# A change to a kernel

A Trainium2 kernel in raw Bass. Each change is traced through the code before it is run; then its result is given, and at the end why.

## The inputs

From the reference program:

~~~python
D_MODEL = 1024
BATCH = 1
SEQ = 512
DEPTH = 2
HEAD_DIM = 64
N_HEADS = 8
N_KV = 2
HPG = N_HEADS // N_KV
ATTN_W = N_HEADS * HEAD_DIM
KV_W = N_KV * HEAD_DIM
CONV_CH = D_MODEL - ATTN_W
CONV_W = 3
D_MIX = ATTN_W + CONV_CH
CMP_BLOCK = 32
CMP_STRIDE = 16
CMP_HIDDEN = 256
SEL_BLOCK = 64
SEL_TOPN = 16
WINDOW = 512
WIN_QBLOCK = 128
SEL_QCHUNK = 64
D_FF = 2816
N_EXPERTS = 8
TOP_K = 2
D_FF_EXPERT = 1408
N_DENSE = (DEPTH + 1) // 2
N_MOE = DEPTH // 2
ALPHA = (2 * DEPTH) ** 0.25
BETA = (8 * DEPTH) ** -0.25
LN_EPS = 1e-5
NEG = -1e30
FORCE = 1e9
SPLIT_WIDTHS = (ATTN_W, KV_W, KV_W, KV_W, KV_W, KV_W, KV_W, 3 * N_HEADS, CONV_CH, CONV_CH, CONV_CH)
D_IN = sum(SPLIT_WIDTHS)
DEPTH_2 = 1
D_RNN = 1024
RNN_BLOCKS = 8
RNN_BLOCK_W = D_RNN // RNN_BLOCKS
CONV_W_2 = 4
LRU_C = 8.0
HEAD_DIM_2 = 128
D_ATTN = N_HEADS * HEAD_DIM_2
ROT_DIM = HEAD_DIM_2 // 4
ROPE_THETA = 500000.0
DILATED_GROUPS = ((128, 1), (512, 4), (2048, 16))
NEG_INF = -1e30
D_IN_2 = sum(IN_WIDTHS)
def setup_inputs(seed=0):
    out = dict(first_inputs(seed))
    for name, value in second_inputs(seed + 1).items():
        if name != "x":
            out[name + "_2"] = value
    return out
def setup_inputs(seed=0):
    import zlib
    import numpy as np
    out = dict(_drawn_inputs(seed))
    spreads = {}
    factors = {'cmp_pos': 3.45,
     'cmp_b1': 8.0,
     'cmp_b2': 7.091,
     'g_norm_2': 8.0,
     'b_mod_2': 6.474,
     'b_gate_2': 42.957,
     'conv_b_2': 8.0,
     'b_a_2': 64.0,
     'b_x_2': 64.0,
     'g_final_2': 8.01}
    for name, (base, spread) in spreads.items():
        noise = np.random.default_rng([zlib.crc32(name.encode()), seed]).standard_normal(out[name].shape)
        drawn = base * np.exp(spread * noise) if base else spread * noise
        out[name] = jnp.asarray(drawn.astype(out[name].dtype))
    for name, factor in factors.items():
        out[name] = (out[name] * factor).astype(out[name].dtype)
    return out
~~~

## The kernel

This version passes the check below. Parts that the changes do not touch are left out, as marked.

~~~python
from contextlib import ExitStack, contextmanager
import numpy as np
import concourse.bass as bass
from concourse import mybir
F32 = mybir.dt.float32
F32R = mybir.dt.float32r
I32 = mybir.dt.int32
U32 = mybir.dt.uint32
ALU = mybir.AluOpType
ACT = mybir.ActivationFunctionType
AX = mybir.AxisListType
P = 128
S = 512
D = 1024
KT = D // P
ST = S // P
DEPTH = 2
HEADS = 8
# ... lines 19 to 35 left out
SCALE2 = HD2 ** -0.5
ROT = 32
RING = 3
PRIMED = 1
C_Q, C_KC, C_VC, C_KS, C_VS, C_KW, C_VW = 0, 512, 640, 768, 896, 1024, 1152
C_GATES = C_VW + KV_W
C_U = C_GATES + 3 * HEADS
C_BG = C_U + CONV_CH
C_CG = C_BG + CONV_CH
K_ID = 0
K_CAUSAL = K_ID + P
# ... lines 47 to 54 stand in the diff
K_ALL = K_STEP + EXPERTS
VECTORS = [("ln_in_g", 8), ("ln_in_b", 8), ("ln1_g", 16), ("ln1_b", 16), ("ln2_g", 16), ("ln2_b", 16),
           ("cmp_b1", 8), ("conv_w", 24), ("b2dup", DEPTH),
           ("g_norm_2", 8), ("b_mod_2", 24), ("b_gate_2", 16), ("conv_w_2", 32),
# ... lines 59 to 91 left out
N_PART = 2 * PT + KT
# ... lines 93 to 103 left out
def granule_order():
    order = [("gu", 0, GU0, i) for i in range(4)]
# ... lines 106 to 110 left out
    return order
ORDER = granule_order()
# ... lines 113 to 115 left out
M_GATES = 6
M_V = 9
B2_X = BASE_2
B2_Z = B2_X + KT
# ... lines 120 to 128 stand in the diff
    j = np.arange(P)[None, :]
    t[:, K_ID:K_ID + P] = (p == j)
    t[:, K_CAUSAL:K_CAUSAL + P] = np.where(j <= p, 0.0, NEG)
    for i in range(ST):
        ends = np.arange(NCMP)[None, :] * 16 + 31
        t[:, K_CMP + i * NCMP:K_CMP + (i + 1) * NCMP] = np.where(ends <= i * P + p, 0.0, NEG)
    t[:, K_VALID] = (p[:, 0] >= 31)
    dist = p + (S - P) - np.arange(S)[None, :]
# ... lines 137 to 148 stand in the diff
    t[:, K_STEP:] = P * e[None, :]
    return t
class Lane:
    def __init__(self, eng, sem):
        self.eng, self.sem, self.n, self.turn = eng, sem, 0, 0
    def step(self, ins):
        ins.then_inc(self.sem, 1)
        self.n += 1
    def settle(self):
        self.eng.wait_ge(self.sem, self.turn + self.n)
    @contextmanager
    def loop(self, count, per):
        with self.eng.Fori(0, count) as i:
            before, outer = self.n, self.turn
            self.turn = outer + i * per
            yield i
            assert self.n == before + per, (self.n - before, per)
            self.turn = outer
        self.n = before + per * count
def build(nc, a, out):
    with ExitStack() as ctx:
        def sb(name, shape, dt=F32, stack=ctx):
            return stack.enter_context(nc.sbuf_tensor(name, shape, dt))
        def sem(name):
            return ctx.enter_context(nc.semaphore(name))
        def at(name, shape, place, dt=F32):
            return nc.alloc_sbuf_tensor_at(name, shape, dt, offset=place)
        bank = [ctx.enter_context(nc.psum_tensor(f"bank{b}", [P, 512], F32)) for b in range(8)]
# ... lines 177 to 181 left out
        cst = sb("cst", [P, K_ALL])
        par = sb("par", [P, 3 * P])
        at_h = nc.sbuf_base
        H = sb("H", [P, KT, S])
        at_hh = nc.sbuf_base
        HH = sb("HH", [P, KT, S], F32R)
        at_hl = nc.sbuf_base
        HL = sb("HL", [P, KT, S], F32R)
        mean_w = sb("mean_w", [P, P])
        eps = sb("eps", [P, 2])
        sq = sb("sq", [P, 2, S])
# ... lines 193 to 196 left out
        ident = cst[:, K_ID:K_ID + P]
# ... lines 198 to 201 left out
        with ExitStack() as s:
# ... lines 203 to 223 left out
            with ExitStack() as s2:
# ... lines 225 to 228 left out
                Z = sb("Z", [P, 2, 2], stack=s2)
# ... lines 230 to 271 left out
        before = at("before", [P, ST + 1, EXPERTS], small + 2688)
# ... lines 273 to 291 left out
        with ExitStack() as s:
            with ExitStack() as s2:
                XC = sb("XC", [P, KT, S], stack=s2)
                IX = sb("IX", [P, KT, S], stack=s2)
                R = sb("R", [P, KT, S], stack=s2)
                M = sb("M", [P, KT, S], stack=s2)
            with ExitStack() as s2:
                GH = sb("GH", [P, KT, S], F32R, stack=s2)
                RH = sb("RH", [P, KT, S], F32R, stack=s2)
                RL = sb("RL", [P, KT, S], F32R, stack=s2)
# ... lines 302 to 307 stand in the diff
                with ExitStack() as s3:
                    lt = sb("lt", [P, 2, S], stack=s3)
                    la2 = sb("la2", [P, S], stack=s3)
                s2.enter_context(nc.sbuf_tensor("wa_place", [P, 2 * KT * P + S + 4], F32))
# ... lines 312 to 316 left out
            t2 = sb("t2", [P, 2, S], stack=s)
            cosT = sb("cosT", [ROT, S], stack=s)
            sinT = sb("sinT", [ROT, S], stack=s)
            with ExitStack() as s2:
                posi = sb("posi", [P, S], I32, stack=s2)
                ang = sb("ang", [ROT, S], stack=s2)
# ... lines 323 to 335 stand in the diff
                oz = sb("oz", [P, S], stack=s2)
            with ExitStack() as s2:
                ZS = sb("ZS", [P, KT, S], stack=s2)
        with ExitStack() as s:
            y_tok = sb("y_tok", [P, ST, D], stack=s)
        sem_cst = sem("constants_landed")
        sem_stage = sem("vectors_landed")
# ... lines 343 to 345 left out
        weights_split = sem("weights_split")
        tile_done = sem("tile_done")
        bank_free = [sem(f"bank_free{b}") for b in range(RING)]
# ... lines 349 to 448 left out
        zs_ready = sem("zs_ready")
        u2_ready = sem("u2_ready")
        u2h_ready = sem("u2h_ready")
# ... lines 452 to 459 stand in the diff
        m2_ready = sem("max2_ready")
        e2_ready = sem("exp2_ready")
        p2_ready = sem("p2_ready")
        t2_done = sem("t2_done")
        pt2_ready = sem("pt2_ready")
        pv2_done = sem("pv2_done")
# ... lines 466 to 469 left out
        def col(name, k):
            c = WHERE[name] + k
            return par[:, c:c + 1]
        def slab(w, c):
            return w[:, c:c + P].rearrange("(k p) n -> p k n", p=P)
        def taken(eng, n):
            eng.wait_ge(bank_free[n % RING], n // RING + 1)
        def take(ins, n):
            ins.then_inc(bank_free[n % RING], 1)
        @block.sync
        def _(sp):
            def load(n, src, kt=KT):
                if not isinstance(n, int) or n >= RING:
                    sp.wait_ge(weights_split, n - (RING - 1))
                sp.dma_start(raw[slot][:, 0:kt, :], src).then_inc(raw_landed[slot], 16)
            def granule(g, owner):
                kind, s, j, i = ORDER[g]
# ... lines 487 to 489 left out
                if kind == "gu":
                    c, w = GU_AT[j], GU_COLS[j]
                    half = KT // 2
                    src = a["moe_wg" if i < 2 else "moe_wu"][0, owner, :, c:c + w] \
                        .rearrange("o (k p) n -> p (o k) n", p=P)[:, half * (i % 2):half * (i % 2) + half, :]
                    dst = raw_m[slot][:, 0:half * w].rearrange("p (k n) -> p k n", n=w)
                else:
                    k = min(2, PT - 2 * i)
                    src = a["moe_wd"][0, owner, 2 * i * P:(2 * i + k) * P, :].rearrange("o (k p) n -> p (o k) n", p=P)
# ... lines 499 to 531 left out
            sp.dma_start(cst[:, :], a["consts"]).then_inc(sem_cst, 16)
            sp.dma_start(x_tok[:, :, :], a["x"].rearrange("b (t p) d -> p (b t) d", p=P)).then_inc(sem_x, 16)
            for l in range(DEPTH):
                w = a["w_in"][l]
                order = [C_KC, C_VC] + [C_Q + P * t for t in range(4)] + [C_GATES, C_KS, C_KW, C_VS, C_VW]
# ... lines 537 to 548 left out
                with sp.Fori(0, DENSE_PARTS) as e:
                    for j in range(N_PART):
                        n = BASE_FFN[0] + e * N_PART + j
                        slot = (BASE_FFN[0] + j) % RING
                        if j < 2 * PT:
                            m = j // 2
                            w = a["ffn_wg" if j % 2 == 0 else "ffn_wu"]
                            load(n, w[0].rearrange("(k p) n -> p k n", p=P)[:, :, bass.ds(e * D_PART + m * P, P)])
                        else:
                            m = j - 2 * PT
                            load(n, a["ffn_wd"][0].rearrange("(e k p) n -> e p k n", p=P, k=PT)[
                                bass.ds(e, 1), :, :, m * P:(m + 1) * P].rearrange("o p k n -> (o p) k n"), PT)
            w2 = a["w_in_2"][0]
            order = [(w2, k * P) for k in range(2 * KT)]
            order += [(w2, 5 * D + k * P) for k in range(KT)]
            for k in range(KT):
# ... lines 565 to 572 stand in the diff
                slot = (BASE_2 + k) % RING
                load(BASE_2 + k, slab(w, c))
            for t in range(ST):
                sp.wait_ge(y_ready2, 2 * (t + 1))
# ... lines 577 to 579 left out
        def _(pool):
            def split(n, slot, kt):
                pool.wait_ge(head_done, n + 1)
                pool.tensor_tensor(rest[slot][:, 0:kt, :], raw[slot][:, 0:kt, :], head[slot][:, 0:kt, :],
                                   ALU.subtract).then_inc(weights_split, 1)
# ... lines 585 to 623 left out
        def _(pe):
            def tile(n, hi, lo, kt=KT, cols=S, use=None, ready=None):
                static = n if isinstance(n, int) else use[0]
                slot = static % RING
                pe.wait_ge(weights_split, n + 1)
                if static >= RING:
                    pe.wait_ge(bank_free[slot], static // RING if isinstance(n, int) else use[1])
                last = None
                for k in range(kt):
                    if ready:
                        ready(k)
                    for w, act, first, final in ((head, hi, True, False), (head, lo, False, False),
                                                 (rest, hi, False, True)):
                        last = pe.matmul(bank[slot][:, 0:cols], w[slot][:, k, :], act[:, k, 0:cols],
                                         start=(k == 0 and first), stop=(k == kt - 1 and final))
                last.then_inc(tile_done, 1)
            def together(n0, hi, lo, ready):
# ... lines 641 to 644 left out
                for k in range(KT):
                    ready(k)
                    for n in range(n0, n0 + 2):
# ... lines 648 to 652 left out
                        if k == KT - 1:
                            last.then_inc(tile_done, 1)
            def tiles(n0, count, hi, lo, ready=None):
                done = 0
                if ready:
                    together(n0, hi, lo, ready)
                    done = 2
                turns_ = (count - done) // RING
                if turns_ > 1:
                    with pe.Fori(0, turns_) as i:
                        for j in range(RING):
                            n = n0 + done + j
                            tile(i * RING + n, hi, lo, use=(n, i + n // RING))
                    done += turns_ * RING
                for j in range(done, count):
                    tile(n0 + j, hi, lo)
# ... lines 669 to 676 left out
            def var(L):
                for k in range(KT):
                    pe.wait_ge(sq_ready, KT * L + k + 1)
                    pe.matmul(bank[4][:, :], mean_w[:, :], sq[:, k % 2, :], start=(k == 0),
                              stop=(k == KT - 1)).then_inc(sq_used, 1)
            def mod_columns():
                pe.wait_ge(mod_summed, MOD_CHUNKS)
                for i in range(N_MOD):
# ... lines 685 to 692 stand in the diff
            for r, rows in enumerate(STAGE_ROWS):
                last = pe.transpose(bank[7][:, r * P:r * P + rows], stage[0:rows, r, :], cst[0:rows, K_ID:K_ID + rows])
            last.then_inc(par_T, 1)
            pe.wait_ge(sem_x, 16)
# ... lines 697 to 704 left out
            def mixer(l):
                n0 = BASE_MIX[l]
                tiles(n0, M_GATES, HH, HL, ready=lambda k: pe.wait_ge(hl_ready, KT * 2 * l + k + 1))
# ... lines 708 to 788 left out
                def piece(t, v):
                    for z in range(3 * v, 3 * v + 3):
                        j, k = z // KT, z % KT
                        n = n0 + 3 * t + j
                        slot = n % RING
                        if k == 0:
                            pe.wait_ge(weights_split, n + 1)
                            pe.wait_ge(bank_free[slot], n // RING)
                        for w, x in ((head, HH), (head, HL), (rest, HH)):
                            last = pe.matmul(bank[slot][:, :], w[slot][:, k, :], x[:, k, :],
                                             start=(k == 0 and w is head and x is HH),
                                             stop=(k == KT - 1 and w is rest))
                        if k == KT - 1:
                            last.then_inc(tile_done, 1)
                def turn(s):
                    t, v = s // 8, s % 8
                    pe.wait_ge(ps_ready, s0 + s + 1)
                    if s >= 1:
                        pe.wait_ge(pts_ready, s0 + s)
                        pe.wait_ge(ptw_ready, s0 + s)
                    if s == 0 or (v == 5 and t < 3):
                        pe.wait_ge(tc_ready, 4 * l + t + (1 if s == 0 else 2))
                    for r in range(2):
                        for k in range(v // 2 + 1):
                            last = pe.transpose(bank[5 + r][:, k * P:(k + 1) * P],
                                                Psw[:, s % 2, r, k * P:(k + 1) * P], ident)
                    last.then_inc(t_done, 1)
                def values(s):
                    t, i, b = s // 8, s % 8 // 2, s % 2
                    pe.wait_ge(pts_ready, s0 + s + 1)
                    pe.wait_ge(ptw_ready, s0 + s + 1)
                    if s % 8 == 0:
                        pe.wait_ge(tc_ready, 4 * l + t + 1)
                        if t + l >= 1:
                            pe.wait_ge(ol_ready, 4 * l + t)
                        for r in range(2):
                            pe.matmul(bank[7][HD * r:HD * r + HD, :], VC[:, t // 2, :],
                                      PTc[:, ST * r:ST * r + ST, :].rearrange("p i q -> p (i q)"),
                                      start=True, stop=False)
                    for k in range(i + 1):
                        for r in range(2):
                            last = pe.matmul(bank[7][HD * r:HD * r + HD, i * P:(i + 1) * P],
                                             V[:, b, k, (t // 2) * HD:(t // 2) * HD + HD], PTsw[:, s % 2, r, k, :],
                                             start=False, stop=(s % 8 == 7 and k == i))
                    last.then_inc(pv_done, 1)
# ... lines 834 to 922 left out
                def turn(q, static, src, chunks):
                    if static >= 2:
                        pe.wait_ge(turn_rest, q - 1)
                    for c in range(chunks):
                        last = pe.transpose(bank[4 + static % 2][:, c * P:(c + 1) * P], src(c), ident)
                    last.then_inc(turn_done, 1)
# ... lines 929 to 975 left out
            def tokens_mixed():
                pe.wait_ge(ys_ready, PRIMED + 2 * SLOTS)
                for t in range(ST):
                    pe.wait_ge(norm_ready, t + 1)
                    for k in CHUNKS:
                        ins = pe.transpose(bank[k][:, t * P:(t + 1) * P], H_tok[:, t, k * P:(k + 1) * P], ident)
                        if t == ST - 1:
                            ins.then_inc(norm_T, 1)
# ... lines 984 to 999 left out
            together(B2_X, HH, HL, lambda k: pe.wait_ge(hl_ready, 3 * KT + k + 1))
            lru_gates(0)
            for k in range(2, KT):
                tile(B2_X + k, HH, HL)
                lru_gates(k - 1)
            lru_gates(KT - 1)
            tiles(B2_Z, 2 * KT, HH, HL)
            for k in range(KT):
# ... lines 1008 to 1073 stand in the diff
            for t in range(ST):
                for b in range(2):
                    q = 2 * t + b
                    pe.wait_ge(xn_ready, 6 * KT)
# ... lines 1078 to 1084 left out
        def _(act):
            lane = Lane(act, act_step)
            for primed in (ys_ready,):
                act.sem_inc(primed, PRIMED)
            act.sem_inc(y_stored, 32)
# ... lines 1090 to 1106 left out
            def make_head(n, kt=KT, use=None):
                static = n if use is None else use[0]
                slot = static % RING
                landed = 16 * (static // RING + 1) if use is None else use[1]
                act.wait_ge(raw_landed[slot], landed)
                if static >= RING:
                    act.wait_ge(tile_done, n - (RING - 1))
                act.activation(head[slot][:, 0:kt, :], raw[slot][:, 0:kt, :], ACT.Copy).then_inc(head_done, 1)
            def heads_ahead(first, count):
                for n in range(first + 2, first + count + 2):
                    if n < N_ALL:
                        make_head(n)
# ... lines 1119 to 1127 left out
            def layer_norm(L, g, b, row, split_=True):
                squares(L, lambda k: act.wait_ge(d_ready, KT * L + k + 1))
                root(L, 0)
                for k in range(KT):
                    act.wait_ge(xn_ready, KT * L + k + 1)
                    act.activation(H[:, k, :], H[:, k, :], ACT.Identity, bias=col(b, row + k),
                                   scale=col(g, row + k)).then_inc(h_ready, 1)
# ... lines 1135 to 1143 left out
                def turned(q, b, dst, chunks):
                    act.wait_ge(turn_done, q + 1)
                    act.activation(dst, bank[4 + b][:, 0:chunks * P].rearrange("p (c n) -> p c n", n=P), ACT.Copy) \
                       .then_inc(turn_head, 1)
# ... lines 1148 to 1259 left out
                def values(b):
                    n = n0 + M_V + b
                    heads_ahead(n, 1)
                    act.wait_ge(tile_done, n + 1)
                    take(act.activation(VT[:, b, :], bank[n % RING][:, :], ACT.Copy), n)
# ... lines 1265 to 1290 left out
                def exps(s):
                    w = (s % 8 // 2 + 1) * P
                    act.wait_ge(max_ready, 2 * (s0 + s + 1))
                    if s >= 2:
                        act.wait_ge(t_done, s0 + s - 1)
                    for r in range(2):
                        act.activation(Psw[:, s % 2, r, 0:w], bank[3 + r][:, 0:w], ACT.Exp,
                                       bias=nb[:, s % 2, r:r + 1], accum_out=Z[:, s % 2, r:r + 1]).then_inc(exp_ready, 1)
                def head_out(t):
                    act.wait_ge(pv_done, s0 + 8 * t + 8)
                    act.activation(MH[:, t, :], bank[7][:, :], ACT.Copy).then_inc(oh_ready, 1)
# ... lines 1302 to 1380 left out
            for k in range(KT):
                act.wait_ge(xn_ready, 4 * KT + k + 1)
                act.activation(HH[:, k, :], t2[:, k % 2, :], ACT.Identity, bias=mod[:, k:k + 1],
                               scale=modg[:, k:k + 1]).then_inc(hh_ready, 1)
# ... lines 1385 to 1404 left out
            def silu_z(k):
                n = B2_Z + k
                heads_ahead(n, 1)
                act.wait_ge(tile_done, n + 1)
                take(act.activation(ZS[:, k, :], bank[n % RING][:, :], ACT.Silu), n)
            for k in range(KT):
                act.wait_ge(ix_ready, k + 1)
                act.activation(XC[:, k, :], R[:, k, :], ACT.Exp, scale=lamc[:, 6, k:k + 1]).then_inc(decay_ready, 1)
# ... lines 1413 to 1423 left out
            for k in range(KT):
                n = B2_ZA + k
                heads_ahead(n, 1)
                act.wait_ge(tile_done, n + 1)
                act.wait_ge(hr_ready, k + 1)
                take(act.activation(XC[:, k, :], bank[n % RING][:, :], ACT.Silu), n)
                act.wait_ge(u2_ready, k + 1)
                act.activation(RH[:, k, :], t2[:, k % 2, :], ACT.Copy).then_inc(u2h_ready, 1)
            act.wait_ge(u2l_ready, KT)
            for k in range(KT):
                n = B2_RNN + 2 * k
                heads_ahead(n, 1)
                act.wait_ge(tile_done, n + 1)
                if k >= 2:
                    taken(act, n + 1 - 4)
# ... lines 1439 to 1485 stand in the diff
                t, b = q // 2, q % 2
                act.wait_ge(y_T, q + 1)
                act.activation(y_tok[:, t, b * S:(b + 1) * S], bank[5 + b][:, :], ACT.Copy).then_inc(y_ready2, 1)
        @block.vector
        def _(dve):
            lane = Lane(dve, vec_step)
            def step(ins):
                lane.step(ins)
                lane.settle()
            for primed in (u_ready,):
                dve.sem_inc(primed, PRIMED)
            dve.memset(mean_w[:, :], 1.0 / D).then_inc(setup_done, 1)
# ... lines 1498 to 1506 left out
            def summed(k):
                if k == 0:
                    return
                ins = dve.tensor_tensor(rstd[:, :], H[:, 0, :] if k == 1 else rstd[:, :], H[:, k, :], ALU.add)
                if k == KT - 1:
                    ins.then_inc(sum_ready, 1)
                else:
                    step(ins)
            def mod_chunk(c):
# ... lines 1516 to 1518 left out
                for k in range(1, KT):
                    ins = dve.scalar_tensor_tensor(out=out, in0=mod_raw[c % RING][:, k, :], scalar=c_act[:, k:k + 1],
# ... lines 1521 to 1523 left out
                ins.then_inc(mod_summed, 1)
# ... lines 1525 to 1753 left out
                def turned(q, b, dst, own, chunks):
                    dve.wait_ge(turn_head, q + 1)
                    dve.tensor_tensor(dst, bank[4 + b][:, 0:chunks * P].rearrange("p (c n) -> p c n", n=P), own,
                                      ALU.subtract).then_inc(turn_rest, 1)
# ... lines 1758 to 1945 left out
            for k in range(KT):
# ... lines 1947 to 1949 left out
                for i in (1, 2, 3):
                    ins = dve.scalar_tensor_tensor(out=XC[:, k, :], in0=xpad[:, i:i + S], scalar=w[i],
# ... lines 1952 to 1954 left out
                ins.then_inc(xc_ready, 1)
# ... lines 1956 to 1965 left out
            def gated_state(k):
                taken(dve, B2_Z + k)
                if k >= 2:
                    dve.wait_ge(u2l_ready, k - 1)
                dve.tensor_tensor(t2[:, k % 2, :], R[:, k, :], ZS[:, k, :], ALU.mult).then_inc(u2_ready, 1)
                dve.wait_ge(u2h_ready, k + 1)
                dve.tensor_tensor(RL[:, k, :], t2[:, k % 2, :], RH[:, k, :], ALU.subtract).then_inc(u2l_ready, 1)
# ... lines 1973 to 1982 left out
            gated_state(KT - 1)
            for k in range(KT):
                n = B2_RNN + 2 * k
                taken(dve, n)
# ... lines 1987 to 2033 stand in the diff
            for k in range(KT):
                n = B2_O + k
                dve.wait_ge(tile_done, n + 1)
                take(dve.scalar_tensor_tensor(out=H[:, k, :], in0=bank[n % RING][:, :],
# ... lines 2038 to 2048 left out
def kernel(**inputs):
# ... lines 2050 to 2053 left out
    for name in _INS + ["consts"]:
        v = constant_table() if name == "consts" else np.ascontiguousarray(inputs[name])
        arrays[f"in_{name}_dram"] = v
        args[name] = nc.dram_tensor(f"in_{name}_dram", v.shape, mybir.dt.from_np(v.dtype),
                                    kind="ExternalInput").ap()
# ... lines 2059 to 2062 left out
~~~

## The check

Each version is built for the chip and then run in the instruction-level simulator with its race detector on. The run must end, and the outputs must be finite and agree with the reference within bounds. A version can fail by a data race, a semaphore race, a deadlock, NaN or inf, wrong values, a read of memory that it has not written, or a refusal by the build. The simulator fills memory that was never written with NaN and refuses most reads of bytes that still belong to an earlier tile.

## Change 1, to the kernel above

~~~diff
--- before.py
+++ after.py
@@ -47,8 +47,7 @@
 K_CMP = K_CAUSAL + P
 K_VALID = K_CMP + ST * NCMP
 K_DIL = K_VALID + 1
-K_ROT = K_DIL + S
-K_FREQ = K_ROT + P
+K_FREQ = K_DIL + S
 K_PAIR = K_FREQ + 1
 K_TRI = K_PAIR + EXPERTS * EXPERTS
 K_STEP = K_TRI + P
@@ -120,9 +119,23 @@
 B2_ZA = B2_Z + KT
 B2_RNN = B2_ZA + KT
 B2_HEAD = B2_RNN + 2 * KT
-B2_ATT = B2_HEAD + 3 * HEADS
-B2_O = B2_ATT + 2 * KT
+B2_TAIL = B2_HEAD + 3 * HEADS
+GATE_AHEAD = 4
+def tail_order():
+    order = [("gate", k) for k in range(GATE_AHEAD)]
+    for k in range(KT):
+        order.append(("att", k))
+        if k + GATE_AHEAD < KT:
+            order.append(("gate", k + GATE_AHEAD))
+    return order
+TAIL = tail_order()
+B2_GATE = [B2_TAIL + TAIL.index(("gate", k)) for k in range(KT)]
+B2_ATT = [B2_TAIL + TAIL.index(("att", k)) for k in range(KT)]
+B2_O = B2_TAIL + 2 * KT
 N_ALL = B2_O + KT
+STEPS2 = HEADS * ST
+FILL = 6
+HALF_TURN = [(i + ROT // 2) % ROT for i in range(ROT)]
 def constant_table():
     t = np.zeros((P, K_ALL), np.float32)
     p = np.arange(P)[:, None]
@@ -137,12 +150,8 @@
     count = ((dist >= 0) & (dist <= 128)).astype(np.float64) + ((dist >= 0) & (dist % 4 == 0)) \
         + ((dist >= 0) & (dist % 16 == 0))
     t[:, K_DIL:K_DIL + S] = np.where(count > 0, np.log(np.maximum(count, 1)) / SCALE2, NEG)
-    half = ROT // 2
-    for i in range(half):
-        t[i + half, K_ROT + i] = -1.0
-        t[i, K_ROT + i + half] = 1.0
     freq = np.float32(500000.0) ** (-np.arange(0, ROT, 2, dtype=np.float32) / np.float32(ROT))
-    t[:ROT, K_FREQ] = np.concatenate([freq, freq])
+    t[:ROT, K_FREQ] = np.concatenate([freq, -freq])
     e = np.arange(EXPERTS)
     t[:, K_PAIR:K_TRI] = (e[None, :] < e[:, None]).astype(np.float32).reshape(1, -1)
     t[:, K_TRI:K_STEP] = (p < j)
@@ -302,6 +311,8 @@
                 GL = sb("GL", [P, KT, S], F32R, stack=s2)
             s.enter_context(nc.sbuf_tensor("three_places", [P, 3 * KT, S], F32))
             with ExitStack() as s2:
+                GS = sb("GS", [P, GATE_AHEAD, S], stack=s2)
+            with ExitStack() as s2:
                 with ExitStack() as s3:
                     WA = sb("WA", [P, 2, KT, P], stack=s3)
                     xpad = sb("xpad", [P, 3 + S], stack=s3)
@@ -323,13 +334,12 @@
                 turns = sb("turns", [ROT, S], I32, stack=s2)
                 turnf = sb("turnf", [ROT, S], stack=s2)
             with ExitStack() as s2:
-                qh = sb("qh", [P, S], stack=s2)
-                kh = sb("kh", [P, S], stack=s2)
+                qh = sb("qh", [P, 2, S], stack=s2)
+                kh = sb("kh", [P, 2, S], stack=s2)
                 vh = sb("vh", [P, S], stack=s2)
-                V2 = sb("V2", [P, ST, P], stack=s2)
+                V2 = sb("V2", [P, 2, ST, P], stack=s2)
                 P2 = sb("P2", [P, 2, S], stack=s2)
                 PT2 = sb("PT2", [P, ST, P], stack=s2)
-                m2 = sb("m2", [P, 2], stack=s2)
                 n2 = sb("n2", [P, 2], stack=s2)
                 z2 = sb("z2", [P, 2], stack=s2)
                 r2 = sb("r2", [P, 2], stack=s2)
@@ -452,8 +462,7 @@
         u2l_ready = sem("u2l_ready")
         ang_ready = sem("angles_ready")
         tab_ready = sem("tables_ready")
-        rot_done = sem("rotation_done")
-        rope_ready = sem("rope_ready")
+        qk_taken = sem("qk_taken")
         v2_done = sem("v2_done")
         v2_ready = sem("v2_ready")
         s2_done = sem("scores2_done")
@@ -565,8 +574,7 @@
                 order += [(w2, 6 * D + k * P), (a["w_out_rnn_2"][0], k * P)]
             for h in range(HEADS):
                 order += [(w2, 2 * D + h * P), (w2, 3 * D + h * P), (w2, 4 * D + h * P)]
-            for k in range(KT):
-                order += [(w2, 7 * D + k * P), (a["w_out_attn_2"][0], k * P)]
+            order += [(w2, 7 * D + k * P) if kind == "gate" else (a["w_out_attn_2"][0], k * P) for kind, k in TAIL]
             order += [(a["w_o_2"][0], k * P) for k in range(KT)]
             assert len(order) == N_ALL - BASE_2
             for k, (w, c) in enumerate(order):
@@ -685,8 +693,6 @@
                     last = pe.matmul(bank[5][:, i:i + 1], mod_sum[:, i * P:(i + 1) * P], ones[:, 0:1],
                                      start=True, stop=True)
                 last.then_inc(mod_done, 1)
-            for primed in (pv2_done,):
-                pe.sem_inc(primed, PRIMED)
             pe.wait_ge(sem_cst, 16)
             pe.wait_ge(sem_stage, 16 * STAGED)
             pe.wait_ge(setup_done, 4)
@@ -1008,66 +1014,79 @@
                 tile(B2_RNN + 2 * k, HH, HL)
                 pe.wait_ge(u2l_ready, KT)
                 tile(B2_RNN + 2 * k + 1, RH, RL)
-            def attend(h, last=False):
-                def piece(v):
-                    for z in range(3 * v, 3 * v + 3) if not last else ():
-                        j, k = z // KT, z % KT
-                        n = B2_HEAD + 3 + j
+            def attention2():
+                fillers = [B2_HEAD + 3 + j for j in range(3 * (HEADS - 1))] + B2_GATE[0:3]
+                filled = [0]
+                def fill(count):
+                    for z in range(filled[0], min(filled[0] + count, len(fillers) * KT)):
+                        n, k = fillers[z // KT], z % KT
                         slot = n % RING
                         if k == 0:
-                            pe.wait_ge(weights_split, 3 * h + n + 1)
-                            pe.wait_ge(bank_free[slot], h + n // RING)
+                            pe.wait_ge(weights_split, n + 1)
+                            pe.wait_ge(bank_free[slot], n // RING)
                         for w, x in ((head, HH), (head, HL), (rest, HH)):
                             ins = pe.matmul(bank[slot][:, :], w[slot][:, k, :], x[:, k, :],
                                             start=(k == 0 and w is head and x is HH),
                                             stop=(k == KT - 1 and w is rest))
                         if k == KT - 1:
                             ins.then_inc(tile_done, 1)
-                for j, src in ((0, qh), (1, kh)):
-                    pe.wait_ge(bank_free[(B2_HEAD + j) % RING], h + (B2_HEAD + j) // RING + 1)
-                    if j == 1:
-                        pe.wait_ge(u2_ready, KT + h)
-                    pe.matmul(bank[3 + j][:, :], cst[:, K_ROT:K_ROT + P], src[:, :], start=True,
-                              stop=True).then_inc(rot_done, 1)
-                pe.wait_ge(bank_free[(B2_HEAD + 2) % RING], h + (B2_HEAD + 2) // RING + 1)
-                for t in range(ST):
-                    ins = pe.transpose(bank[5][:, t * P:(t + 1) * P], vh[:, t * P:(t + 1) * P], ident)
-                ins.then_inc(v2_done, 1)
-                piece(0)
-                pe.wait_ge(rope_ready, 2 * h + 2)
-                def scores2(i):
+                    filled[0] += count
+                def values_turned(h):
+                    taken(pe, B2_HEAD + 3 * h + 2)
+                    if h >= 2:
+                        pe.wait_ge(u2_ready, KT + h - 1)
+                    for t in range(ST):
+                        ins = pe.transpose(bank[3 + h % 2][:, t * P:(t + 1) * P], vh[:, t * P:(t + 1) * P], ident)
+                    ins.then_inc(v2_done, 1)
+                def scores2(s):
+                    h, i = s // ST, s % ST
                     w = (i + 1) * P
-                    if i >= 2:
-                        pe.wait_ge(e2_ready, 4 * h + i - 1)
-                    pe.matmul(bank[6 + i % 2][:, 0:w], qh[:, i * P:w], kh[:, 0:w], start=True, stop=False)
-                    pe.matmul(bank[6 + i % 2][:, 0:w], ident, cst[:, K_DIL + (3 - i) * P:K_DIL + S], start=False,
-                              stop=True).then_inc(s2_done, 1)
-                scores2(0)
-                pe.wait_ge(v2_ready, h + 1)
-                for i in range(ST):
-                    if i < ST - 1:
-                        scores2(i + 1)
-                        piece(2 * i + 1)
-                    pe.wait_ge(p2_ready, 4 * h + i + 1)
-                    if i >= 1:
-                        pe.wait_ge(pt2_ready, 4 * h + i)
+                    if i == 0:
+                        taken(pe, B2_HEAD + 3 * h)
+                        taken(pe, B2_HEAD + 3 * h + 1)
+                    if s >= 2:
+                        pe.wait_ge(m2_ready, s - 1)
+                    pe.matmul(bank[6 + s % 2][:, 0:w], qh[:, h % 2, i * P:w], kh[:, h % 2, 0:w], start=True, stop=True) \
+                      .then_inc(s2_done, 1)
+                def turn(s):
+                    pe.wait_ge(p2_ready, s + 1)
+                    if s >= 1:
+                        pe.wait_ge(pt2_ready, s)
+                    for k in range(s % ST + 1):
+                        ins = pe.transpose(bank[5][:, k * P:(k + 1) * P], P2[:, s % 2, k * P:(k + 1) * P], ident)
+                    ins.then_inc(t2_done, 1)
+                def values(s):
+                    h, i = s // ST, s % ST
+                    pe.wait_ge(pt2_ready, s + 1)
+                    if i == 0:
+                        pe.wait_ge(v2_ready, h + 1)
                     for k in range(i + 1):
-                        ins = pe.transpose(bank[5][:, k * P:(k + 1) * P], P2[:, i % 2, k * P:(k + 1) * P], ident)
-                    ins.then_inc(t2_done, 1)
-                    piece(min(2 * i + 2, 7))
-                    pe.wait_ge(pt2_ready, 4 * h + i + 1)
-                    for k in range(i + 1):
-                        ins = pe.matmul(bank[4][:, i * P:(i + 1) * P], V2[:, k, :], PT2[:, k, :],
+                        ins = pe.matmul(bank[3 + h % 2][:, i * P:(i + 1) * P], V2[:, h % 2, k, :], PT2[:, k, :],
                                         start=(k == 0), stop=(k == i))
                     ins.then_inc(pv2_done, 1)
-            tiles(B2_HEAD, 3, HH, HL)
-            with pe.Fori(0, HEADS - 1) as h:
-                attend(h)
-            attend(HEADS - 1, last=True)
-            for k in range(KT):
-                tile(B2_ATT + 2 * k, HH, HL)
-                pe.wait_ge(u2l_ready, 2 * KT)
-                tile(B2_ATT + 2 * k + 1, RH, RL)
+                for j in range(3):
+                    tile(B2_HEAD + j, HH, HL)
+                fill(FILL // 2)
+                values_turned(0)
+                fill(FILL // 2)
+                scores2(0)
+                for s in range(STEPS2):
+                    fill(FILL // 3)
+                    if s + 1 < STEPS2:
+                        scores2(s + 1)
+                    fill(FILL // 3)
+                    if s % ST == 3 and s + 1 < STEPS2:
+                        values_turned(s // ST + 1)
+                    turn(s)
+                    fill(FILL // 3)
+                    values(s)
+            attention2()
+            for kind, k in TAIL[3:]:
+                if kind == "gate":
+                    tile(B2_GATE[k], HH, HL)
+                else:
+                    pe.wait_ge(u2l_ready, 2 * KT)
+                    tile(B2_ATT[k], RH, RL)
             pe.wait_ge(u2l_ready, 3 * KT)
             tiles(B2_O, KT, GH, GL)
             var(5)
@@ -1439,47 +1458,81 @@
                 take(act.activation(t2[:, k % 2, :], bank[n % RING][:, :], ACT.Sigmoid, bias=col("b_gate_2", k)), n)
                 heads_ahead(n + 1, 1)
             make_head(B2_HEAD + 2)
-            def attend(h, last=False):
-                for j, o in enumerate((qh, kh, vh)):
-                    n = B2_HEAD + j
-                    act.wait_ge(tile_done, h * 3 + n + 1)
-                    take(act.activation(o[:, :], bank[n % RING][:, :], ACT.Copy), n)
-                for j in range(2 if last else 3):
-                    n = B2_HEAD + 3 + j
-                    make_head(h * 3 + n, use=(n, 16 * h + 16 * (n // RING + 1)))
-                def turned(i):
-                    act.wait_ge(t2_done, 4 * h + i + 1)
-                    act.wait_ge(pv2_done, PRIMED + 4 * h + i)
+            def attention2():
+                def taken_in(h, j):
+                    n = B2_HEAD + 3 * h + j
+                    act.wait_ge(tile_done, n + 1)
+                    if j == 2:
+                        if h >= 1:
+                            act.wait_ge(v2_done, h)
+                        take(act.activation(vh[:, :], bank[n % RING][:, :], ACT.Copy), n)
+                    else:
+                        if h >= 2:
+                            act.wait_ge(s2_done, ST * (h - 1))
+                        act.activation((qh, kh)[j][:, h % 2, :], bank[n % RING][:, :], ACT.Copy).then_inc(qk_taken, 1)
+                    make_head(n + 3)
+                def gate_in(k):
+                    n = B2_GATE[k]
+                    take(act.activation(GS[:, k % GATE_AHEAD, :], bank[n % RING][:, :], ACT.Sigmoid,
+                                        bias=col("b_gate_2", KT + k)), n)
+                def exps(s):
+                    w = (s % ST + 1) * P
+                    act.wait_ge(m2_ready, s + 1)
+                    act.activation(P2[:, s % 2, 0:w], P2[:, s % 2, 0:w], ACT.Exp, bias=n2[:, s % 2:s % 2 + 1],
+                                   scale=-1.0, accum_out=z2[:, s % 2:s % 2 + 1]).then_inc(e2_ready, 1)
+                def turned(s):
+                    i = s % ST
+                    act.wait_ge(t2_done, s + 1)
+                    if s >= 1:
+                        act.wait_ge(pv2_done, s)
                     act.activation(PT2[:, 0:i + 1, :], bank[5][:, 0:(i + 1) * P].rearrange("p (k q) -> p k q", q=P),
                                    ACT.Copy).then_inc(pt2_ready, 1)
-                for i in range(ST):
-                    w = (i + 1) * P
-                    act.wait_ge(m2_ready, 4 * h + i + 1)
-                    if i >= 2:
-                        act.wait_ge(t2_done, 4 * h + i - 1)
-                    act.activation(P2[:, i % 2, 0:w], bank[6 + i % 2][:, 0:w], ACT.Exp, bias=n2[:, i % 2:i % 2 + 1],
-                                   scale=SCALE2, accum_out=z2[:, i % 2:i % 2 + 1]).then_inc(e2_ready, 1)
-                    if i >= 1:
-                        turned(i - 1)
-                turned(ST - 1)
-                act.wait_ge(u2_ready, h + KT + 1)
-                act.activation(RH[:, bass.ds(h, 1), :].rearrange("p o n -> p (o n)"), oz[:, :], ACT.Copy) \
-                   .then_inc(u2h_ready, 1)
-            with act.Fori(0, HEADS - 1) as h:
-                attend(h)
-            attend(HEADS - 1, last=True)
-            for k in range(KT):
-                n = B2_ATT + 2 * k
-                heads_ahead(n, 1)
-                act.wait_ge(tile_done, n + 1)
-                if k >= 2:
-                    taken(act, n + 1 - 4)
-                take(act.activation(t2[:, k % 2, :], bank[n % RING][:, :], ACT.Sigmoid, bias=col("b_gate_2", KT + k)),
-                     n)
-                heads_ahead(n + 1, 1)
-                act.wait_ge(u2_ready, 2 * KT + k + 1)
-                act.activation(GH[:, k, :], P2[:, k % 2, :], ACT.Copy).then_inc(u2h_ready, 1)
-            heads_ahead(B2_O, KT)
+                def head_out(h):
+                    act.wait_ge(u2_ready, h + KT + 1)
+                    act.activation(RH[:, h, :], oz[:, :], ACT.Copy).then_inc(u2h_ready, 1)
+                for j in range(3):
+                    taken_in(0, j)
+                exps(0)
+                for s in range(STEPS2):
+                    h, i = s // ST, s % ST
+                    last = h == HEADS - 1
+                    if i == 0 and not last:
+                        taken_in(h + 1, 0)
+                    if i == 3 and not last:
+                        taken_in(h + 1, 2)
+                    if s + 1 < STEPS2:
+                        exps(s + 1)
+                    if i == 1 and not last:
+                        taken_in(h + 1, 1)
+                    turned(s)
+                    if i == 0 and h >= 1:
+                        head_out(h - 1)
+                    if last and i < 3:
+                        make_head(B2_GATE[i] + 3)
+                    if last and i == 2:
+                        act.wait_ge(tile_done, B2_GATE[1] + 1)
+                        gate_in(0)
+                        gate_in(1)
+                gate_in(2)
+                head_out(HEADS - 1)
+            attention2()
+            for n, (kind, k) in enumerate(TAIL):
+                n += B2_TAIL
+                if n < B2_GATE[3]:
+                    continue
+                if kind == "gate":
+                    act.wait_ge(tile_done, n + 1)
+                    if k >= GATE_AHEAD:
+                        taken(act, B2_ATT[k - GATE_AHEAD])
+                    take(act.activation(GS[:, k % GATE_AHEAD, :], bank[n % RING][:, :], ACT.Sigmoid,
+                                        bias=col("b_gate_2", KT + k)), n)
+                    make_head(n + 3)
+                else:
+                    make_head(n + 3)
+                    act.wait_ge(u2_ready, 2 * KT + k + 1)
+                    act.activation(GH[:, k, :], P2[:, k % 2, :], ACT.Copy).then_inc(u2h_ready, 1)
+            for n in range(B2_O, N_ALL - 3):
+                make_head(n + 3)
             squares(5, lambda k: taken(act, B2_O + k))
             root(5, 1)
             for q in range(2 * ST):
@@ -1987,47 +2040,73 @@
                 dve.wait_ge(tile_done, n + 2)
                 take(dve.tensor_tensor(M[:, k, :], t2[:, k % 2, :], bank[(n + 1) % RING][:, :], ALU.mult), n + 1)
             taken(dve, B2_RNN + 2 * KT - 1)
-            with lane.loop(HEADS, 2 * 2 + 2 * ST) as h:
-                for j, x in enumerate((qh, kh)):
-                    dve.wait_ge(rot_done, 2 * h + j + 1)
-                    lane.step(dve.tensor_tensor(t2[0:ROT, 0, :], bank[3 + j][0:ROT, :], sinT[:, :], ALU.mult))
-                    lane.step(dve.tensor_tensor(t2[0:ROT, 1, :], x[0:ROT, :], cosT[:, :], ALU.mult))
-                    lane.settle()
-                    dve.tensor_tensor(x[0:ROT, :], t2[0:ROT, 0, :], t2[0:ROT, 1, :], ALU.add).then_inc(rope_ready, 1)
-                    dve.wait_ge(rope_ready, 2 * h + j + 1)
-                dve.wait_ge(v2_done, h + 1)
-                dve.tensor_copy(V2[:, :, :], bank[5][:, :].rearrange("p (t n) -> p t n", n=P)).then_inc(v2_ready, 1)
-                def maxima2(i):
+            def attention2():
+                def rope(h, j):
+                    n = B2_HEAD + 3 * h + j
+                    x = (qh, kh)[j]
+                    dve.wait_ge(qk_taken, 2 * h + j + 1)
+                    step(dve.tensor_tensor(t2[0:ROT, 0, :], bank[n % RING][0:ROT, :], sinT[:, :], ALU.mult))
+                    step(dve.stream_shuffle(t2[0:ROT, 1, :], t2[0:ROT, 0, :], HALF_TURN))
+                    step(dve.tensor_tensor(bank[n % RING][0:ROT, :], bank[n % RING][0:ROT, :], cosT[:, :], ALU.mult))
+                    take(dve.tensor_tensor(x[0:ROT, h % 2, :], bank[n % RING][0:ROT, :], t2[0:ROT, 1, :], ALU.add), n)
+                def values_taken(h):
+                    dve.wait_ge(v2_done, h + 1)
+                    dve.tensor_copy(V2[:, h % 2, :, :], bank[3 + h % 2][:, :].rearrange("p (t n) -> p t n", n=P))                        .then_inc(v2_ready, 1)
+                def maxima2(s):
+                    i = s % ST
                     w = (i + 1) * P
-                    dve.wait_ge(s2_done, 4 * h + i + 1)
-                    step(dve.tensor_reduce(m2[:, i % 2:i % 2 + 1], bank[6 + i % 2][:, 0:w], AX.X, ALU.max))
-                    dve.tensor_scalar(n2[:, i % 2:i % 2 + 1], m2[:, i % 2:i % 2 + 1], -SCALE2, None, ALU.mult) \
-                       .then_inc(m2_ready, 1)
+                    dve.wait_ge(s2_done, s + 1)
+                    if s >= 2:
+                        dve.wait_ge(t2_done, s - 1)
+                    dve.tensor_tensor_reduce(P2[:, s % 2, 0:w], bank[6 + s % 2][:, 0:w],
+                                             cst[:, K_DIL + (3 - i) * P:K_DIL + S], -SCALE2, 3.0e38, ALU.add, ALU.min,
+                                             accum_out=n2[:, s % 2:s % 2 + 1]).then_inc(m2_ready, 1)
+                def scaled(s):
+                    w = (s % ST + 1) * P
+                    dve.wait_ge(e2_ready, s + 1)
+                    step(dve.reciprocal(r2[:, s % 2:s % 2 + 1], z2[:, s % 2:s % 2 + 1]))
+                    dve.tensor_scalar(P2[:, s % 2, 0:w], P2[:, s % 2, 0:w], r2[:, s % 2:s % 2 + 1], None, ALU.mult) \
+                       .then_inc(p2_ready, 1)
+                def head_gated(h):
+                    dve.wait_ge(pv2_done, ST * (h + 1))
+                    dve.wait_ge(u2l_ready, h + KT)
+                    dve.tensor_tensor(oz[:, :], bank[3 + h % 2][:, :], XC[:, h, :], ALU.mult).then_inc(u2_ready, 1)
+                def head_rest(h):
+                    dve.wait_ge(u2h_ready, h + KT + 1)
+                    dve.tensor_tensor(RL[:, h, :], oz[:, :], RH[:, h, :], ALU.subtract).then_inc(u2l_ready, 1)
+                rope(0, 0)
+                rope(0, 1)
+                values_taken(0)
                 maxima2(0)
-                for i in range(ST):
-                    w = (i + 1) * P
-                    if i < ST - 1:
-                        maxima2(i + 1)
-                    dve.wait_ge(e2_ready, 4 * h + i + 1)
-                    step(dve.reciprocal(r2[:, i % 2:i % 2 + 1], z2[:, i % 2:i % 2 + 1]))
-                    dve.tensor_scalar(P2[:, i % 2, 0:w], P2[:, i % 2, 0:w], r2[:, i % 2:i % 2 + 1], None, ALU.mult) \
-                       .then_inc(p2_ready, 1)
-                dve.wait_ge(pv2_done, PRIMED + 4 * h + ST)
-                dve.wait_ge(u2l_ready, h + KT)
-                dve.tensor_tensor(oz[:, :], bank[4][:, :], XC[:, bass.ds(h, 1), :].rearrange("p o n -> p (o n)"),
-                                  ALU.mult).then_inc(u2_ready, 1)
-                dve.wait_ge(u2h_ready, h + KT + 1)
-                dve.tensor_tensor(RL[:, bass.ds(h, 1), :].rearrange("p o n -> p (o n)"), oz[:, :],
-                                  RH[:, bass.ds(h, 1), :].rearrange("p o n -> p (o n)"), ALU.subtract) \
-                   .then_inc(u2l_ready, 1)
+                scaled(0)
+                for s in range(STEPS2):
+                    h, i = s // ST, s % ST
+                    last = h == HEADS - 1
+                    if i == 0 and h >= 1:
+                        head_gated(h - 1)
+                    if s + 1 < STEPS2:
+                        maxima2(s + 1)
+                    if i == 0 and not last:
+                        rope(h + 1, 0)
+                    if i == 3 and not last:
+                        values_taken(h + 1)
+                    if s + 1 < STEPS2:
+                        scaled(s + 1)
+                    if i == 0 and h >= 1:
+                        head_rest(h - 1)
+                    if i == 1 and not last:
+                        rope(h + 1, 1)
+                head_gated(HEADS - 1)
+                head_rest(HEADS - 1)
+            attention2()
             for k in range(KT):
-                n = B2_ATT + 2 * k
-                taken(dve, n)
-                dve.wait_ge(tile_done, n + 2)
+                n = B2_ATT[k]
+                taken(dve, B2_GATE[k])
+                dve.wait_ge(tile_done, n + 1)
                 if k >= 2:
                     dve.wait_ge(u2l_ready, 2 * KT + k - 1)
-                take(dve.tensor_tensor(P2[:, k % 2, :], t2[:, k % 2, :], bank[(n + 1) % RING][:, :], ALU.mult), n + 1)
-                taken(dve, n + 1)
+                take(dve.tensor_tensor(P2[:, k % 2, :], GS[:, k % GATE_AHEAD, :], bank[n % RING][:, :], ALU.mult), n)
+                taken(dve, n)
                 dve.tensor_tensor(P2[:, k % 2, :], P2[:, k % 2, :], M[:, k, :], ALU.add).then_inc(u2_ready, 1)
                 dve.wait_ge(u2h_ready, 2 * KT + k + 1)
                 dve.tensor_tensor(GL[:, k, :], P2[:, k % 2, :], GH[:, k, :], ALU.subtract).then_inc(u2l_ready, 1)
~~~

### Trace

1. Hunks, in order.
- Constants: K_ROT removed; the second half of K_FREQ negated.
- Tile numbers: TAIL, B2_GATE, B2_ATT become a list order; STEPS2 = 32, FILL = 6.
- SBUF: GS [P,4,S] is added after "three_places"; qh, kh, V2 double; m2 is dropped.
- Semaphores: rot_done and rope_ready give way to qk_taken; the pv2_done priming goes.
- SP: loads follow TAIL.
- PE: attention unrolled; banks 3/4 hold V turns and outputs, 5 the P turns, 6/7 the scores.
- ACT: taken_in, gate_in, exps in place on P2, tail loop by TAIL.
- DVE: rope through stream_shuffle, fused min reduction, head pipelining, tail reading GS.

2. Rope arithmetic. The removed matrix gave out[i] = -x[i+16] and out[i+16] = x[i], times sin. Now t2[:,0] = x*sinT, where rows 16..31 have negated angles, so row i+16 holds -x[i+16]*sin. HALF_TURN moves row i+16 to row i and row i to row i+16. Both halves match, and cos is even. The lines that build sinT from negative angles are left out. Operands: each tensor_tensor has one PSUM input and writes fp32, and the shuffle is SBUF to SBUF on 32 partitions. Legal.

3. Do both readers of a q bank finish before PE reuses it? ACT copies and raises qk_taken; DVE waits `2 * h + j + 1`; only the last DVE add calls `take`. ACT order per head is j=0 at i=0, j=1 at i=1, so the counts 2h+1, 2h+2 are exact. For h>=2, qh[h%2] is rewritten after `s2_done, ST * (h - 1)`, meaning all scores of head h-2 are done. Chained DVE steps use `step`, which settles each read-after-write.

4. Fill counts. 21 + 3 = 24 tiles give 192 k-units; PE runs 6 before scores2(0) and 6 per step. For head h+1, q ends at unit 24h+8, k at 24h+16, v at 24h+24. Before the second fill of step 4h+1 there are 24h+14 units, afterwards 24h+16, which frees ACT's taken_in(h+1,1) in that step. At values_turned in step 4h+3 there are 24h+28. For h=0, filler HEAD+3 needs make_head in taken_in(0,0) and rope(0,0), both unconditional. For h=7 the fillers are gates 0 to 2, whose heads come from taken_in(7,0..2). No cycle appears.

5. Score pipeline. Banks 6/7: scores2(s) waits m2_ready s-1, so maxima2(s-2) has read. P2: maxima2(s) waits t2_done s-1, so turn(s-2) has read. P2 = -SCALE2*(score+mask), n2 its minimum, then exp(-P2+n2): the same softmax if the fused instruction scales before reducing. 8.8e28 stays below 3.0e38. The old path added the mask by matmul; its sum is now on DVE.

6. Banks 3/4. values_turned(2) writes bank 3 after u2_ready >= 9, which head_gated(0) gives as the ninth increment. values(8) waits v2_ready 3, so the V copy has left that bank. PT2: turned(s) waits pv2_done s, unprimed, consistent with the removed PRIMED. vh: taken_in(h,2) waits v2_done h. oz: head_gated(h) waits u2l_ready h+8, which covers ACT's copy and DVE's subtraction for h-1. These close.

7. TAIL = g0 g1 g2 g3 a0 g4 a1 g5 a2 g6 a3 g7 a4 a5 a6 a7. Each tile n's head comes once from make_head, with tile_done n-2; SP order uses the same list. The last head makes TAIL+3..5, g3 makes TAIL+6, a7 makes B2_O+2, and the closing loop starts at B2_O+3. Closed by `for n in range(B2_O, N_ALL - 3)`.

8. Where does GS lie? Let the base of this ExitStack be b. XC, IX, R, M are each 8*512*4 = 16384 bytes: M spans b+49152 to b+65536. That inner stack closes; GH, RH, RL, GL take the same places, so GL equals M's span. "three_places" then holds 3*8*512*4 = 49152 bytes, ending at b+49152. GS is opened immediately after, in its own stack: b+49152 to b+57344. So GS[:,j] is byte for byte M[:,j] and GL[:,j], j = 0..3. Lines 312 to 316 come after this allocation and cannot move it.

9. Is M dead when GS is written? The RNN loop writes `M[:, k, :]` from t2 and the bank. The tail still reads it: `dve.tensor_tensor(P2[:, k % 2, :], P2[:, k % 2, :], M[:, k, :], ALU.add)`. gate_in(0) and gate_in(1) run in ACT's step 30, gate_in(2) after the loop, g3 in the tail. All four precede their reads, since DVE waits `taken(dve, B2_GATE[k])`. So the RNN part of chunks 0..3 is replaced by sigmoid gates: finite but wrong. The old path kept gates in t2, outside M.

10. Is there also an unordered pair? Take GL[:,0] against g4, which writes GS[:,0]. ACT handles a0 first: it waits u2_ready 17, so DVE's read of M[:,0] is done, then writes GH[:,0] and raises u2h_ready to 17. ACT then does g4 after tile_done and `taken(act, B2_ATT[0])`; that take precedes the GL write. DVE, on u2h_ready 17, writes GL[:,0]. Could tile_done for g4 carry the order? PE's tail waits only u2l_ready 2*KT = 16, bank_free and weights_split; GL[:,0]'s increment makes 17. make_head and SP waits carry none either. So ACT's GS[:,0] write and DVE's GL[:,0] write overlap with nothing ordering them. The same holds for g5/GL[:,1], g6/GL[:,2], g7/GL[:,3]. Depending on who lands last, GL holds a residual or a sigmoid.

11. Space: the new tensors add 4096 + 2 * 2048 - 2048 = 6144 bytes for qh, kh, V2 (2048 + 2048 + 2048), less m2. The sum just written used mixed terms; the three doublings give 2048 each, 6144 in all. The total cannot be formed from the printed lines. The sibling ZS is last read by gated_state(7), before PE's `u2l_ready, KT` wait and hence before tile B2_HEAD; closed.

12. Ranking. The aliasing of GS with M and GL is fixed by the allocation order. It yields a write-write pair without order in the tail (found during the run), and wrong values visible only when outputs are compared. No earlier hang or refusal was found. The forecast is a data race, with wrong values as the runner-up.

Verdict before the run: it fails with a data race (chance of passing: 9 in 100).

### Result

The version read memory that it had not written, or went out of bounds.

~~~text
RuntimeError: Attempt to read data for sbuf tensor M (id: 128) accessed memory that's potentially conflicting with
  - GS (line 180, 
~~~

## Trying a fix

Steps 8 and 9 found it. The message names M (id 128) as the tensor being read and GS as the conflict; "line 180" belongs to GS, and the text is cut there. A repair needs four gate places apart from M and GL. t2 and sq supply them without new space.

~~~diff
--- before.py
+++ after.py
@@ -312,6 +312,4 @@
             s.enter_context(nc.sbuf_tensor("three_places", [P, 3 * KT, S], F32))
             with ExitStack() as s2:
-                GS = sb("GS", [P, GATE_AHEAD, S], stack=s2)
-            with ExitStack() as s2:
                 with ExitStack() as s3:
                     WA = sb("WA", [P, 2, KT, P], stack=s3)
@@ -327,4 +325,6 @@
             lamc = sb("lamc", [P, 8, KT], stack=s)
             t2 = sb("t2", [P, 2, S], stack=s)
+            GS = [place[:, half, :] for place in (t2, sq) for half in range(2)]
+            assert len(GS) == GATE_AHEAD
             cosT = sb("cosT", [ROT, S], stack=s)
             sinT = sb("sinT", [ROT, S], stack=s)
@@ -1474,5 +1474,5 @@
                 def gate_in(k):
                     n = B2_GATE[k]
-                    take(act.activation(GS[:, k % GATE_AHEAD, :], bank[n % RING][:, :], ACT.Sigmoid,
+                    take(act.activation(GS[k % GATE_AHEAD], bank[n % RING][:, :], ACT.Sigmoid,
                                         bias=col("b_gate_2", KT + k)), n)
                 def exps(s):
@@ -1525,5 +1525,5 @@
                     if k >= GATE_AHEAD:
                         taken(act, B2_ATT[k - GATE_AHEAD])
-                    take(act.activation(GS[:, k % GATE_AHEAD, :], bank[n % RING][:, :], ACT.Sigmoid,
+                    take(act.activation(GS[k % GATE_AHEAD], bank[n % RING][:, :], ACT.Sigmoid,
                                         bias=col("b_gate_2", KT + k)), n)
                     make_head(n + 3)
@@ -2106,5 +2106,5 @@
                 if k >= 2:
                     dve.wait_ge(u2l_ready, 2 * KT + k - 1)
-                take(dve.tensor_tensor(P2[:, k % 2, :], GS[:, k % GATE_AHEAD, :], bank[n % RING][:, :], ALU.mult), n)
+                take(dve.tensor_tensor(P2[:, k % 2, :], GS[k % GATE_AHEAD], bank[n % RING][:, :], ALU.mult), n)
                 taken(dve, n)
                 dve.tensor_tensor(P2[:, k % 2, :], P2[:, k % 2, :], M[:, k, :], ALU.add).then_inc(u2_ready, 1)
~~~

M keeps its bytes, and the GS/GL pair disappears. The last rope reads t2 in step 25; its take leads through scores2(28) and m2_ready to ACT before step 30. squares(5) follows the last gate read through PE's wait on 3 * KT. No space is added. The remaining risk is a left-out use of sq between the fifth norm and squares(5), or a numerical fault in the new rope or reduction that this stop hid. Chance of passing: 83 in 100.

The patched version passed the check.

The pass confirms that the gates may lie in `t2` and `sq`, and that behind the first fault the patch left no second one that the check finds; the patched version was not run on a chip. The patch cures the fault: the aliasing goes, and no wait is added. It gives up the separate `GS` tensor, while the four slots and the tail order stay. That left-out lines make no use of `sq` between its two norms was assumed.

## Why change 1 failed

The deciding rule comes from the check: most reads under an old tensor's name are refused when the same bytes were last written under a newer tensor's name. Before the change the sigmoids went to `t2`. The lines that place `t2` are partly left out, but the earlier version read `M` after writing gates to `t2` and passed, so the two do not overlap there. The first read at fault is likely the tail's k = 0 addition, since the message names no instruction.

A chip would be harmed (not run): the addition would take gate values in place of the RNN part for chunks 0 to 3.

The trace in hindsight. The forecast was wrong in step 12, not in the search. Steps 8 and 9 had the bytes and the readers right. Step 9 called the result "finite but wrong", and step 12 said wrong values are "visible only when outputs are compared". That assumed the run would continue, though the check "refuses most reads of bytes that still belong to an earlier tile".

Step 12 also ranked the race first. By step 10's own order, the `GL[:, 0]` write follows DVE's read of `M[:, 0]`, so the refused read comes before the `GS`/`GL` pair can meet. The unordered pair itself stands in the printed waits, though no run shows it. The patched version lacks it, because its gate slots lie in `t2` and `sq`, outside `GL`.

Step 11's first sum subtracts 2048, which no tensor accounts for (`m2` is 8 bytes per partition), as the step itself half admits. Its total of 6144 for the three doublings is right.

To carry over. When a change opens a new SBUF tensor inside nested allocation stacks, add up its byte range against the other tensors and look for a read of shared bytes under one name after those same bytes were last written under another. A write to other bytes does no harm: the tail may read `M[:, 1, :]` after it has written `GL[:, 0, :]`. This checker stops at the refused read, before any value is compared.
